# A change to a kernel

A Trainium2 kernel in raw Bass. Each change is traced through the code before it is run; then its result is given, and at the end why.

## The inputs

From the reference program:

~~~python
D_MODEL = 1024
BATCH = 1
SEQ = 256
DEPTH = 1
CHUNK = 64
N_ATTN_HEADS = 8
HEAD_DIM = 64
ATTN_WIDTH = N_ATTN_HEADS * HEAD_DIM
CONV_GROUPS = 8
CONV_WIDTH_CH = 512
CONV_K = 3
Q_BLOCK = 128
FFN_HIDDEN = int(math.ceil(8 * D_MODEL / 3 / 256) * 256)
RMS_EPS = 1e-6
_COLS = [ATTN_WIDTH, ATTN_WIDTH, ATTN_WIDTH, N_ATTN_HEADS,
         CONV_WIDTH_CH, CONV_WIDTH_CH, CONV_WIDTH_CH,
         D_MODEL, D_MODEL]
IN_COLS = sum(_COLS)
_SPLITS = list(np.cumsum(_COLS)[:-1])
MEM_LEN = 256
RET_HEADS = 4
RET_HEAD_DIM = 128
RET_WIDTH = RET_HEADS * RET_HEAD_DIM
DIFF_HEADS = 4
DIFF_HALF_DIM = 64
DIFF_V_DIM = 2 * DIFF_HALF_DIM
DIFF_WIDTH = DIFF_HEADS * DIFF_V_DIM
MIX_WIDTH = RET_WIDTH + DIFF_WIDTH
IN_COLS_2 = 4 * RET_WIDTH + 3 * DIFF_WIDTH
MEM_HEADS = 4
MEM_HEAD_DIM = D_MODEL // MEM_HEADS
D_FF = 2816
CHUNK_2 = 128
EPS = 1e-6
NEG_BIG = -1e30
_drawn_inputs = setup_inputs
def setup_inputs(seed=0):
    out = dict(first_inputs(seed))
    for name, value in second_inputs(seed + 1).items():
        if name != "x":
            out[name + "_2"] = value
    return out
def setup_inputs(seed=0):
    import zlib
    import numpy as np
    out = dict(_drawn_inputs(seed))
    spreads = {}
    factors = {'norm_ffn1_2': 8.0,
     'norm_mix_2': 4.164,
     'ret_norm_2': 8.0,
     'diff_q_norm_2': 8.0,
     'diff_k_norm_2': 8.0,
     'diff_norm_2': 64.0,
     'norm_mem_q_2': 8.0,
     'norm_mem_kv_2': 8.0,
     'mem_q_norm_2': 8.0,
     'mem_k_norm_2': 8.0,
     'norm_ffn2_2': 26.08,
     'norm_out_2': 8.384}
    for name, (base, spread) in spreads.items():
        noise = np.random.default_rng([zlib.crc32(name.encode()), seed]).standard_normal(out[name].shape)
        drawn = base * np.exp(spread * noise) if base else spread * noise
        out[name] = __import__('jax').numpy.asarray(drawn.astype(out[name].dtype))
    for name, factor in factors.items():
        out[name] = (out[name] * factor).astype(out[name].dtype)
    return out
~~~

## The kernel

This version passes the check below. Parts that the changes do not touch are left out, as marked.

~~~python
from contextlib import ExitStack
import concourse.bass as bass
from concourse import mybir
F32 = mybir.dt.float32
F32R = mybir.dt.float32r
ALU = mybir.AluOpType
ACT = mybir.ActivationFunctionType
AX = mybir.AxisListType.X
P = 128
T = 256
D = 1024
KD = D // P
# ... lines 13 to 32 left out
def through_banks(chunks, first=0):
    for i, c in enumerate(chunks):
# ... lines 35 to 49 left out
    return n + 1 if n < 7 else n
A_TOKX, A_F, A_LOGF, A_CUM = 0, 1, 2, 3
A_TOK2, A_DQ = 4, 5
A_DK = [6, 7]
# ... lines 54 to 60 stand in the diff
    with ExitStack() as ctx:
        def sb(name, shape, dt=F32):
            return ctx.enter_context(nc.sbuf_tensor(name, shape, dt))
        def sem(name):
            return ctx.enter_context(nc.semaphore(name))
# ... lines 66 to 68 left out
        x_T = sb("x_T", [P, KD, T])
        act_hi = sb("act_hi", [P, KD, T], F32R)
        act_lo = sb("act_lo", [P, KD, T], F32R)
        mix_hi = sb("mix_hi", [P, KD, T], F32R)
        mix_lo = sb("mix_lo", [P, KD, T], F32R)
        ffn_hi = sb("ffn_hi", [P, 2, T], F32R)
        ffn_lo = sb("ffn_lo", [P, 2, T], F32R)
        k_mem = sb("k_mem", [P, KD, T])
        v_mem = sb("v_mem", [P, 2, D])
# ... lines 78 to 81 left out
        tok = sb("tok", [P, 2])
        tok_mem = sb("tok_mem", [P, 2])
        sq_acc = sb("sq_acc", [P, 2, T])
        sq_tmp = sb("sq_tmp", [P, 2, T])
        h_sq = sb("h_sq", [P, 2, T])
        h_std = sb("h_std", [P, 2, T])
# ... lines 88 to 94 left out
        table = sb("table", [P, 8, T])
        par_rows = sb("par_rows", [P, P])
        par = sb("par", [P, P])
        first_rows = sb("first_rows", [KD, P])
        first_gain = sb("first_gain", [P, KD])
        wf = sb("wf", [P, KD, 8])
# ... lines 101 to 104 left out
        small = sb("small", [P, 160])
        eps_t = sb("eps_t", [P, 1])
        natural = gate[:, 0:8, :].rearrange("p a b -> p (a b)").rearrange("p (t d) -> p t d", t=2)
# ... lines 108 to 111 left out
        wf_hi = mix_hi[:, 0:4, :].rearrange("p a b -> p (a b)").rearrange("p (k n) -> p k n", k=KD)
        wf_lo = mix_lo[:, 0:4, :].rearrange("p a b -> p (a b)").rearrange("p (k n) -> p k n", k=KD)
# ... lines 114 to 116 left out
        k_flat = k_mem[:, :, :].rearrange("p a b -> p (a b)")
        z_T = k_flat[:, 0:4 * (T + 2)].rearrange("p (a t) -> p a t", a=4)
        y_T = k_flat[:, 1040:1040 + 2 * T].rearrange("p (a t) -> p a t", a=2)
        gate_c, gate_a = gate[:, 0:8, :], gate[:, 8:16, :]
# ... lines 121 to 126 stand in the diff
        rq_T, rk_T = gate[:, 8:12, :], gate[:, 12:16, :]
        rv_tok = [forget[:, 2 * t:2 * t + 2, :].rearrange("p a b -> p (a b)") for t in range(2)]
        a_T0 = gate[:, 0:4, :]
# ... lines 130 to 136 left out
        ident = const[:, C_ID:C_ID + P]
# ... lines 138 to 141 left out
        eps = eps_t[:, :]
        raw_k = L1[:, :, :].rearrange("p a b -> p (a b)").rearrange("p (t n) -> p t n", t=2)
        tok_std = small[:, 56:58]
        q_eps, q_f = small[:, 58:60], small[:, 60:68]
        k_eps, k_f = small[:, 68:70], small[:, 72:80]
        diff_eps, diffk_eps = small[:, 80:82], small[:, 82:84]
        diff_f, diffk_f = small[:, 84:100], small[:, 100:116]
# ... lines 149 to 154 stand in the diff
        pair = [b[:, :].rearrange("p (a t) -> p a t", a=2) for b in bank]
        quad = [b[:, :].rearrange("p (a t) -> p a t", a=4) for b in bank]
# ... lines 157 to 163 stand in the diff
        wf_landed, mem_landed, table_landed = sem("wf_landed"), sem("mem_landed"), sem("table_landed")
        landed = [sem(f"landed{i}") for i in range(RING)]
        hi_done, lo_done, used = sem("hi_done"), sem("lo_done"), sem("used")
# ... lines 167 to 171 left out
        x_turned, x_done = sem("x_turned"), sem("x_done")
        act_hi_done, act_lo_done = sem("act_hi_done"), sem("act_lo_done")
        sq_done, sum_done, std_done, rs_done = sem("sq_done"), sem("sum_done"), sem("std_done"), sem("rs_done")
# ... lines 175 to 194 left out
        silu_done, h_done = sem("silu_done"), sem("h_done")
        ffn_hi_done, ffn_lo_done = sem("ffn_hi_done"), sem("ffn_lo_done")
        lam_done, lamx_done = sem("lam_done"), sem("lamx_done")
# ... lines 198 to 204 stand in the diff
            engine.wait_ge(up_free_act if c in BY_ACT else up_free, FREED[c])
        def parameters(engine):
            engine.wait_ge(zeroed, 1)
            def rows(r, n, src, cols=P, at=0):
# ... lines 209 to 216 stand in the diff
            rows(DIFN, 1, a["diff_norm_2"])
            rows(MQN, 2, a["mem_q_norm_2"][0].rearrange("(k p) -> k p", p=P))
            rows(MKN, 2, a["mem_k_norm_2"][0].rearrange("(k p) -> k p", p=P))
# ... lines 220 to 226 left out
        def store(engine, t, j):
            cols = slice(512 * j, 512 * j + 512)
            engine.dma_start(out[0, P * t:P * t + P, cols], natural[:, t, cols]).then_inc(stored, 16)
        @block.sync
        def _(sp):
            def slot(c):
                return c % RING
            def free(c):
                if isinstance(c, int) and c < RING:
                    return
                sp.wait_ge(lo_done, c - RING + 1)
            def whole(c, w, col, place):
                free(c)
                sp.dma_start(stage[:, place, :].rearrange("p (k n) -> p k n", k=KD),
                             w.rearrange("(k p) n -> p k n", p=P)[:, :, bass.ds(col, 2 * P)]
                             ).then_inc(landed[place], 16)
            def rows(c, w, r, n, col, width, place):
                free(c)
                sp.dma_start(stage[:, place, :].rearrange("p (k n) -> p k n", k=n),
# ... lines 246 to 250 left out
            def feed_forward(base, w_g, g_col, w_u, u_col, w_d):
                whole(base, w_g, g_col, slot(base))
                whole(base + 1, w_u, u_col, slot(base + 1))
                with sp.Fori(0, PAIRS - 2) as t:
                    c = base + 2 + t * 3
                    whole(c, w_g, t * 256 + (g_col + 256), slot(base + 2))
                    rows(c + 1, w_d, t * 256, 2, 0, D, slot(base + 3))
# ... lines 258 to 261 left out
                for i in range(2):
                    rows(last - 1 + i, w_d, (PAIRS - 2 + i) * 256, 2, 0, D, slot(last - 1 + i))
            for t in range(2):
                sp.dma_start(natural[:, t, :], a["x"][0, t * P:t * P + P, :]).then_inc(x_landed, 16)
            wholes(Q, w_in, 0, 3)
            parameters(sp)
# ... lines 268 to 274 left out
            wholes(MEMV[0], a["mem_w_kv_2"][0], D, 3)
            feed_forward(FFN[1], a["ffn1_w1_2"][0], 0, a["ffn1_w3_2"][0], 0, a["ffn1_w2_2"][0])
            wholes(MEMV[3], a["mem_w_kv_2"][0], D + 3 * 256, 1)
            for c, col in ((DQ, 2048), (DK, 2560), (DV, 3072), (RQ, 0), (RK, 512), (RV, 1024), (RG, 1536)):
                wholes(c, w_in2, col, 2)
            for j in range(4):
                rows(OUT2 + j, a["w_out_2"][0], 512 if j < 2 else 0, 4, 512 * (j % 2), 512, slot(OUT2 + j))
# ... lines 282 to 287 stand in the diff
                store(sp, 0, j)
            sp.wait_ge(stored, 64)
        @block.tensor
        def _(pe):
# ... lines 292 to 299 left out
            def up_product(dst, place, hi, lo, ready=None, base=0):
                wh = w_hi[:, place, :].rearrange("p (k n) -> p k n", k=KD)
                wl = w_lo[:, place, :].rearrange("p (k n) -> p k n", k=KD)
                if ready is None:
                    for m in range(2):
                        for k in range(KD):
                            mm = three(dst[:, m, :], wh[:, k, m * P:m * P + P], wl[:, k, m * P:m * P + P],
                                       hi[:, k, :], lo[:, k, :], k == 0, k == KD - 1)
                else:
                    for k in range(KD):
                        pe.wait_ge(ready, base + k + 1)
                        for m in range(2):
                            mm = three(dst[:, m, :], wh[:, k, m * P:m * P + P], wl[:, k, m * P:m * P + P],
                                       hi[:, k, :], lo[:, k, :], k == 0 and m == 0, k == KD - 1, group=False)
                mm.then_inc(used, 1)
            def up(c, hi, lo, ready=None, base=0):
                up_bank(c)
                up_product(pair[UP + BANK[c]], c % RING, hi, lo, ready, base)
            def up_tok(c, hi, lo, ready=None):
                up_bank(c)
                wh = w_hi[:, c % RING, :].rearrange("p (k n) -> p k n", k=KD)
                wl = w_lo[:, c % RING, :].rearrange("p (k n) -> p k n", k=KD)
                for t in range(2):
                    for k in range(KD):
                        if ready is not None and t == 0:
                            pe.wait_ge(ready, k + 1)
                        xs = slice(t * P, t * P + P)
                        mm = three(pair[UP + BANK[c]][:, t, :], hi[:, k, xs], lo[:, k, xs],
                                   wh[:, k, :], wl[:, k, :], k == 0, k == KD - 1)
                mm.then_inc(used, 1)
            def sums(n):
                pe.wait_ge(sq_done, n + 1)
                if n:
                    pe.wait_ge(std_done, n)
# ... lines 334 to 340 stand in the diff
                        mm = pe.matmul(bank[SUM][:, t:t + 1], sq_acc[:, i, t * P:t * P + P], ones[:, 0:1],
                                       start=i == 0, stop=i == 1)
                mm.then_inc(sum_done, 1)
            def aux(n):
                if n:
                    pe.wait_ge(aux_free, n)
            def turn_rs(n, which, norm):
                pe.wait_ge(rs_done, made(norm))
                aux(n)
                pe.transpose(bank[AUX][:, 0:P], which[:, 0:P], ident)
                pe.transpose(bank[AUX][:, P:2 * P], which[:, P:T], ident).then_inc(aux_done, 1)
            def logits(g, first, bias):
# ... lines 353 to 356 left out
                for par_ in range(2):
                    dst = pair[ACC + b][:, par_, 0:nk]
                    mm = pe.matmul(dst, q_pad[:, par_, b, qt * P:qt * P + P], k_T[:, b, 0:nk],
                                   start=True, stop=not bias)
                    if bias:
                        mm = pe.matmul(dst, sel[:, 2 * b + par_, :], negc[:, 0:nk], start=False, stop=True)
                mm.then_inc(lg_done, 1)
            def down(c, place, hid_hi, hid_lo, first, done=None, cleared=None):
# ... lines 365 to 367 left out
                for m in range(KD):
                    if cleared is not None and m % 2 == 0:
                        pe.wait_ge(cleared, m // 2 + 1)
                    for k in range(2):
                        ms = slice(m * P, m * P + P)
                        mm = three(pair[ACC + m // 2][:, m % 2, :], wh[:, k, ms], wl[:, k, ms], hid_hi[:, k, :],
                                   hid_lo[:, k, :], first and k == 0 and m % 2 == 0, done is not None and k == 1,
                                   group=False)
                    if done is not None and m % 2 and m < KD - 1:
# ... lines 377 to 383 left out
            def feed_forward(f, prep, norm, extra=None):
# ... lines 385 to 389 left out
                def body(t, first):
# ... lines 391 to 396 left out
                    up_product(pair[AUX if first else UP], s[0], act_hi, act_lo)
# ... lines 398 to 402 left out
                    up_product(pair[UP + 1], s[2], act_hi, act_lo)
# ... lines 404 to 413 left out
            pe.transpose(bank[SUM][:, 0:KD], first_rows[:, :], ident[0:KD, 0:KD]).then_inc(gain_turned, 1)
            pe.wait_ge(x_landed, 32)
            for b in range(4):
                for m in range(2):
                    for t in range(2):
                        d0 = (2 * b + m) * P
                        mm = pe.transpose(pair[ACC + b][:, m, t * P:t * P + P], natural[:, t, d0:d0 + P], ident)
                mm.then_inc(x_turned, 1)
            for _ in range(9):
                pe.matmul(bank[AUX][:, 0:P], ident, ident, start=True, stop=True)
            up(Q, act_hi, act_lo, act_lo_done, 0)
            pe.wait_ge(const_landed, 16)
# ... lines 426 to 432 stand in the diff
            turn_rs(A_TOKX, rs, 0)
            pe.wait_ge(par_ready, 2)
            pe.matmul(bank[SUM][:, 0:2], ones, lam_p, start=True, stop=True).then_inc(lam_done, 1)
# ... lines 436 to 438 left out
            for k in range(KD):
                mm = three(bank[AUX][:, 0:T], wf_hi[:, k, :], wf_lo[:, k, :], act_hi[:, k, :], act_lo[:, k, :],
                           k == 0, k == KD - 1)
# ... lines 442 to 448 left out
            for t in range(2):
                mm = pe.transpose(bank[AUX][:, t * P:t * P + P], logf[:, t * P:t * P + P], ident)
# ... lines 451 to 453 left out
            pe.matmul(bank[AUX][:, 0:8], tri[:, 0:P], logf_tok[:, 0, :], start=True, stop=True)
            pe.matmul(bank[AUX][:, 8:16], tri[:, P:T], logf_tok[:, 0, :], start=True, stop=False)
            pe.matmul(bank[AUX][:, 8:16], tri[:, 0:P], logf_tok[:, 1, :], start=False, stop=True)
            pe.matmul(bank[AUX][0:8, T:2 * T], logf_tok[:, 0, :], tri, start=True, stop=False)
            pe.matmul(bank[AUX][0:8, T + P:2 * T], logf_tok[:, 1, :], tri[:, 0:P],
# ... lines 459 to 462 left out
            pe.wait_ge(x_done, 4)
# ... lines 464 to 472 left out
            def turn_probs(e, tile, src, maps, e0):
# ... lines 474 to 476 left out
                for i in range(4):
                    mm = pe.transpose(quad[ACC + (e - e0) % 4][:, i, :], src(maps + i), ident)
# ... lines 479 to 616 left out
            pe.wait_ge(at_done, 1)
# ... lines 618 to 655 left out
            def query_squares(h):
                pe.wait_ge(qsq_done, h + 1)
                if h % 2 == 0:
                    aux(A_QMEM[h // 2])
                for t in range(2):
                    for i in range(2):
                        mm = pe.matmul(bank[AUX][:, 2 * h + t:2 * h + t + 1], q_sq[h % 2][:, i, t * P:t * P + P],
# ... lines 663 to 672 left out
            def mem_turn(h):
                pe.wait_ge(p_done, 4 + h + 1)
                for k in range(2):
                    for t in range(2):
                        mm = pe.transpose(pair[TURN[h]][:, k, t * P:t * P + P],
                                          p_mem[:, 2 * h + t, k * P:k * P + P], ident)
# ... lines 679 to 691 left out
            def mem_output(h):
                pe.wait_ge(mixlo_done, 8 + 2 * h + 2)
                s = slice(2 * h, 2 * h + 2)
# ... lines 695 to 697 left out
            sums_by_token(7)
# ... lines 699 to 716 left out
            mem_values(2)
            mem_values(3)
            mem_output(2)
# ... lines 720 to 734 stand in the diff
            def hi(c, place=None):
                place = c % RING if place is None else place
                if isinstance(c, int):
# ... lines 738 to 740 left out
                    act.activation(w_hi[:, place, :], stage[:, place, :], copy).then_inc(hi_done, 1)
            def hi_in_loop(t, first):
# ... lines 743 to 745 left out
                act.activation(w_hi[:, place, :], stage[:, place, :], copy).then_inc(hi_done, 1)
            def gained(gains, col, pairs_done, after, blocks=range(KD)):
                for b in blocks:
                    act.wait_ge(x_done, pairs_done + b // 2 + 1)
                    if b == 0 and after:
                        act.wait_ge(used, after)
                    act.activation(act_hi[:, b, :], x_T[:, b, :], copy,
                                   scale=gains[:, col + b:col + b + 1]).then_inc(act_hi_done, 1)
            def warm(function):
                act.activation(small[:, 6:7], eps, function)
            def last_squares():
                act.activation(h_sq[:, :, :], x_T[:, KD - 2:KD, :], ACT.Square).then_inc(msq_done, 1)
            def deviation(n):
                act.wait_ge(sum_done, n + 1)
                if n:
                    act.wait_ge(rs_done, made(n - 1))
                act.activation(std[:, :], bank[SUM][:, 0:T], ACT.Sqrt, bias=eps, scale=1.0 / D).then_inc(std_done, 1)
            def result(c):
                act.wait_ge(used, c + 1)
                return pair[UP + BANK[c]]
            def scaled_tok(c, to, r):
                src = result(c)
                for t in range(2):
                    e = act.activation(to[t], src[:, t, :], copy, scale=r[:, t:t + 1])
                e.then_inc(up_free_act, 1)
            def keep_m(p, src):
                if p % 2:
                    act.activation((h_sq if p == 1 else h_std)[:, :, :], src, ACT.Square).then_inc(msq_done, 1)
                return act.activation(m_T[:, 2 * p:2 * p + 2, :], src, copy)
            def down_ready(f, p):
# ... lines 776 to 779 left out
                return pair[ACC + p]
            def exps(tile, L, nk):
                act.wait_ge(max_done, tile + 1)
                o = 8 * (tile % 2)
                for m in range(8):
                    e = act.activation(L[:, m, 0:nk], L[:, m, 0:nk], table_exp, bias=nmax[:, o + m:o + m + 1],
                                       accum_out=psum_[:, o + m:o + m + 1])
                e.then_inc(exp_done, 1)
            def feed_forward(f, extra=None):
# ... lines 789 to 792 left out
                def hidden_hi(t, i, after, to):
# ... lines 794 to 796 left out
                    act.activation(to, h_T, copy).then_inc(ffn_hi_done, 1)
# ... lines 798 to 814 left out
            act.dma_start(ident, a["consts"][:, C_ID:C_ID + P]).then_inc(ident_landed, 16)
# ... lines 816 to 827 left out
            act.activation(wf_hi[:, :, 0:8], wf[:, :, :], copy).then_inc(wf_hi_done, 1)
# ... lines 829 to 834 left out
            act.activation(lam_e, bank[SUM][:, 0:2], table_exp).then_inc(lamx_done, 1)
# ... lines 836 to 843 left out
            act.activation(fe[0:8, :], fe[0:8, :], ACT.Ln, bias=1.0).then_inc(fln_done, 1)
# ... lines 845 to 851 left out
            def conv_hi(b):
# ... lines 853 to 855 left out
                act.activation(mix_hi[:, b, :], y_T[:, b % 2, :], copy).then_inc(mixhi_done, 1)
            def keep_probs(e, to):
                act.wait_ge(tp_done, e + 1)
                act.activation(to, quad[ACC + (e if e < 6 else e - 6) % 4], copy).then_inc(tp_free, 1)
# ... lines 860 to 879 left out
            for b in range(4):
                act.wait_ge(pv_done, b + 1)
                act.activation(mix_hi[0:64, 4 + b, :], pair[ACC + b][0:64, 0, :], copy)
                act.activation(mix_hi[64:P, 4 + b, :], pair[ACC + b][64:P, 1, :], copy).then_inc(mixhi_done, 1)
# ... lines 884 to 892 left out
            for i in range(4):
# ... lines 894 to 896 left out
                act.activation(act_hi[:, 2 * i:2 * i + 2, :], gate_c[:, 2 * i:2 * i + 2, :], copy).then_inc(act_hi_done, 2)
# ... lines 898 to 900 left out
            def key_read(h):
# ... lines 902 to 906 left out
                act.activation(raw_k[:, :, s], src, copy).then_inc(up_free_act, 1)
            out1(0)
            hi(27)
            for b in range(KD):
# ... lines 911 to 913 left out
                act.activation(mix_hi[:, b, :], mem_T[:, b, :], copy,
                               scale=par[:, G_MEMKV + b:G_MEMKV + b + 1]).then_inc(mem_hi_done, 1)
            out1(1)
            hi(28)
            act.wait_ge(sum_done, 2)
            act.wait_ge(rs_done, 1)
            act.activation(tok_std, bank[SUM][:, 0:2], ACT.Sqrt, bias=eps, scale=1.0 / D).then_inc(std_done, 1)
# ... lines 921 to 943 left out
            def memory_keys():
                for h in range(4):
                    act.wait_ge(k_turned, h + 1)
                    for i in range(2):
                        e = act.activation(k_mem[:, 2 * h + i, :], pair[ACC + h][:, i, :], copy,
                                           scale=par[:, MKN + i:MKN + i + 1])
# ... lines 950 to 977 left out
            def diff_query(j):
                src = result(DQ + j)
                act.activation(q_sq[j][:, :, :], src, ACT.Square).then_inc(dqsq_done, 1)
# ... lines 981 to 985 left out
            def diff_key_squares(j):
                act.activation(k_sq[j], result(DK + j), ACT.Square).then_inc(ksq_done, 1)
# ... lines 988 to 994 left out
            def diff_keys(j):
                act.wait_ge(aux_done, A_DK[j] + 1)
                act.activation(k_T[:, 2 * j:2 * j + 2, :], pair[AUX], copy, scale=par[:, DKN:DKN + 1]).then_inc(aux_free, 1)
# ... lines 998 to 1035 left out
            def head_deviations(t, to, summed, done):
                act.wait_ge(summed, t + 1)
                s = to[:, 4 * t:4 * t + 4]
                act.activation(s, s, ACT.Sqrt, bias=eps, scale=1.0 / P).then_inc(done, 1)
# ... lines 1040 to 1047 left out
            def diff_hi(t):
# ... lines 1049 to 1051 left out
                act.activation(mix_hi[:, 4:8, t * P:t * P + P], quad[AUX], copy, scale=par[:, DIFN:DIFN + 1]).then_inc(dhi_done, 1)
# ... lines 1053 to 1074 left out
            for t in range(2):
                act.wait_ge(y_done, 4 + t + 1)
                act.activation(mix_hi[:, 0:4, t * P:t * P + P], rg_s[:, :, t * P:t * P + P], copy).then_inc(rhi_done, 1)
# ... lines 1078 to 1082 left out
            def query(h):
# ... lines 1084 to 1086 left out
                act.activation(q_sq[h % 2][:, :, :], src, ACT.Square).then_inc(qsq_done, 1)
                for i in range(2):
                    e = act.activation(mem_T[:, 2 * h + i, :], src[:, i, :], copy, scale=par[:, MQN + i:MQN + i + 1])
                e.then_inc(up_free_act, 1)
            def query_deviation(b):
                act.wait_ge(std_done, 8)
                act.wait_ge(aux_done, A_QMEM[b] + 1)
                for t in range(2):
                    s = slice(4 * b + t, 4 * b + 4, 2)
                    e = act.activation(q_f[:, s], bank[AUX][:, s], ACT.Sqrt, bias=q_eps[:, t:t + 1])
                e.then_inc(aux_free, 1)
            def mem_exps(h):
                act.wait_ge(max_done, 4 + h + 1)
                for t in range(2):
                    i = 2 * h + t
                    e = act.activation(p_mem[:, i, :], pair[SCORES[h]][:, t, :], table_exp, bias=nmax[:, i:i + 1],
                                       scale=q_f[:, i:i + 1], accum_out=psum_[:, i:i + 1])
                e.then_inc(exp_done, 1)
            def mem_out(h):
                act.wait_ge(tp_done, 9 + h + 1)
                act.activation(p_memT[:, h % 2, :, :], pair[TURN[h]], copy).then_inc(tp_free, 1)
            def mem_hi(h):
# ... lines 1109 to 1111 left out
                act.activation(mix_hi[:, 2 * h:2 * h + 2, :], pair[VALUES[h]], copy).then_inc(mixhi_done, 2)
            warm(ACT.Sqrt)
# ... lines 1114 to 1139 left out
            gained(par, G_FFN2, 20, MEMQ + 4)
            last_squares()
            hi(130)
            deviation(8)
            warm(ACT.Silu)
# ... lines 1145 to 1163 stand in the diff
        @block.vector
        def _(dve):
            steps = [0]
# ... lines 1167 to 1170 left out
            def over(r, n=2, p=slice(0, P)):
                return r[p, None, :].to_broadcast([p.stop - p.start, n, T])
# ... lines 1173 to 1182 left out
            def gained(gains, col, prep, blocks=range(KD)):
                for b in blocks:
                    dve.wait_ge(act_hi_done, 8 * prep + b + 1)
                    dve.scalar_tensor_tensor(act_lo[:, b, :], x_T[:, b, :], gains[:, col + b:col + b + 1],
                                             act_hi[:, b, :].bitcast(F32), ALU.mult, ALU.subtract
                                             ).then_inc(act_lo_done, 1)
            def factor(n, to):
                dve.wait_ge(std_done, n + 1)
                dve.reciprocal(to[:, :], std[:, :]).then_inc(rs_done, 1)
                dve.wait_ge(rs_done, made(n))
            def result(c):
                dve.wait_ge(used, c + 1)
                return pair[UP + BANK[c]]
            def scaled(c, to, r):
                dve.tensor_tensor(to, result(c), over(r), ALU.mult).then_inc(up_free, 1)
            def keep_tok(n, to):
                dve.wait_ge(aux_done, n + 1)
                dve.tensor_copy(to[:, :], bank[AUX][:, 0:2 * P:P]).then_inc(aux_free, 1)
                dve.wait_ge(aux_free, n + 1)
            def softmax_max(tile, L, nk):
                o = 8 * (tile % 2)
                dve.wait_ge(dve_step, steps[0])
                dve.tensor_reduce(nmax[:, o:o + 8], L[:, :, 0:nk], AX, ALU.max, negate=True).then_inc(max_done, 1)
# ... lines 1206 to 1210 left out
            def read_scores(g, first):
# ... lines 1212 to 1215 left out
                for i in range(2):
                    m = 2 * b + i
                    src = pair[ACC + b][:, i, 0:nk]
                    if first == 0:
                        ins = dve.scalar_tensor_tensor(L[:, m, :], src, c_tok[:, qt, m:m + 1],
                                                       causal[:, T - nk:T], ALU.add, ALU.add)
# ... lines 1222 to 1226 left out
            def feed_forward(f):
# ... lines 1228 to 1231 left out
                def up_part(t, i, chunk, to=ffn_lo[:, :, :], of=ffn_hi[:, :, :]):
                    n = f * PAIRS + i + 1
                    dve.wait_ge(used, t * 3 + (chunk + 1))
                    dve.tensor_tensor(u_s, pair[UP + 1], over(rs), ALU.mult).then_inc(up_free, 1)
# ... lines 1236 to 1264 left out
            def post_pair(p, col, n, count):
# ... lines 1266 to 1269 left out
                ins.then_inc(x_done, 1)
                dve.wait_ge(x_done, count + p + 1)
# ... lines 1272 to 1278 left out
            dve.tensor_copy(first_gain[:, :], bank[SUM][:, 0:KD]).then_inc(gain_done, 1)
            for b in range(4):
                dve.wait_ge(x_turned, b + 1)
                dve.tensor_copy(x_T[:, 2 * b:2 * b + 2, :], pair[ACC + b]).then_inc(x_done, 1)
            dve.wait_ge(x_done, 4)
# ... lines 1284 to 1302 left out
            dve.tensor_copy(par[:, :], bank[SUM][:, 0:P]).then_inc(par_ready, 1)
# ... lines 1304 to 1318 left out
            dve.tensor_tensor(fz[0:8, :], bank[AUX][0:8, 0:T], rs[0:8, :], ALU.mult).then_inc(aux_free, 1)
# ... lines 1320 to 1337 left out
            dve.tensor_scalar(negc[0:8, :], bank[AUX][0:8, T:2 * T], -1.0, None, ALU.mult).then_inc(aux_free, 1)
# ... lines 1339 to 1411 left out
            for j in range(2):
# ... lines 1413 to 1419 left out
                for i in range(2):
                    s = slice(4 * j + 2 * i, 4 * j + 2 * i + 2)
                    dve.tensor_tensor(gate_c[:, s, :], gate_c[:, s, :], gate_a[:, s, :], ALU.add).then_inc(merged, 1)
# ... lines 1423 to 1429 left out
            for b in range(4):
                dve.wait_ge(memt_turned, b + 1)
                dve.tensor_copy(mem_T[:, 2 * b:2 * b + 2, :], pair[ACC + b]).then_inc(memt_done, 1)
# ... lines 1433 to 1439 left out
            dve.wait_ge(std_done, 2)
            dve.scalar_tensor_tensor(k_eps, tok_std, EPS, tok_std, ALU.mult, ALU.mult).then_inc(keps_done, 1)
            dve.reciprocal(tok_mem[:, :], tok_std).then_inc(rs_done, 1)
# ... lines 1443 to 1465 left out
            def half_residual(f, count):
                for p in range(4):
                    src = down_ready(f, p)
                    xs = x_T[:, 2 * p:2 * p + 2, :]
                    dve.scalar_tensor_tensor(xs, src, 0.5, xs, ALU.mult, ALU.add).then_inc(x_done, 1)
                    dve.wait_ge(x_done, count + p + 1)
# ... lines 1472 to 1485 left out
            def diff_key_sums(j):
                dve.wait_ge(ksq_done, j + 1)
                dve.tensor_reduce(diffk_f[:, 8 * j:8 * j + 8], groups(k_sq[j]), AX, ALU.add).then_inc(ksum_done, 1)
# ... lines 1489 to 1531 left out
            for t in range(2):
# ... lines 1533 to 1535 left out
                dve.tensor_tensor(diff_n[:, t, :].rearrange("p (h e) -> p h e", h=4), quad[DIFF_OUT[t]],
                                  f[:, :, None].to_broadcast([P, 4, P]), ALU.mult).then_inc(dn_done, 1)
# ... lines 1538 to 1547 left out
            dve.tensor_tensor(a_T1, quad[ACC + 2], decay[:, :, 0:P], ALU.mult).then_inc(at_done, 1)
# ... lines 1549 to 1569 left out
            for t in range(2):
                dve.wait_ge(rt_done, t + 1)
                g = rg_s[:, :, t * P:t * P + P]
                dve.scalar_tensor_tensor(g, quad[UP + t], par[:, RETN:RETN + 1], g, ALU.mult, ALU.mult).then_inc(y_done, 1)
# ... lines 1574 to 1579 left out
            for p in range(4):
# ... lines 1581 to 1588 left out
                dve.tensor_tensor(xs, pair[ACC + p], xs, ALU.add).then_inc(x_done, 1)
                dve.wait_ge(x_done, 16 + p + 1)
                if p % 2:
                    gained(par, G_MEMQ, 5, range(2 * p - 2, 2 * p))
            gained(par, G_MEMQ, 5, range(6, KD))
# ... lines 1594 to 1596 left out
            def mem_max(h):
                dve.wait_ge(lg_done, 16 + h + 1)
                s = slice(2 * h, 2 * h + 2)
                then(dve.tensor_reduce(nmax[:, s], pair[SCORES[h]], AX, ALU.max, negate=True))
                dve.wait_ge(qf_done, h // 2 + 1)
                dve.tensor_tensor(nmax[:, s], nmax[:, s], q_f[:, s], ALU.mult).then_inc(max_done, 1)
            def mem_normal(h):
                dve.wait_ge(exp_done, 4 + h + 1)
                s = slice(2 * h, 2 * h + 2)
                then(dve.reciprocal(prec[:, s], psum_[:, s]))
                dve.tensor_tensor(p_mem[:, s, :], p_mem[:, s, :], prec[:, s, None].to_broadcast([P, 2, T]), ALU.mult
                                  ).then_inc(p_done, 1)
            def mem_lo(h):
                s = slice(2 * h, 2 * h + 2)
# ... lines 1611 to 1615 left out
            dve.wait_ge(sum_done, 8)
            dve.tensor_scalar(q_eps, bank[SUM][:, 0:2], T * EPS / D, T * EPS * EPS, ALU.mult, ALU.add).then_inc(std_done, 1)
# ... lines 1618 to 1636 left out
            for p in range(4):
# ... lines 1638 to 1641 left out
                xs = x_T[:, 2 * p:2 * p + 2, :]
                dve.tensor_tensor(xs, pair[ACC + p], xs, ALU.add).then_inc(x_done, 1)
                dve.wait_ge(x_done, 20 + p + 1)
                if p:
                    gained(par, G_FFN2, 6, range(2 * p - 2, 2 * p))
            gained(par, G_FFN2, 6, range(6, KD))
            lo(129)
            lo(130)
            factor(8, rs)
# ... lines 1651 to 1667 stand in the diff
            def then(ins):
                steps[0] += 1
                ins.then_inc(pool_step, 1)
                pool.wait_ge(pool_step, steps[0])
            def squares(n, src, ready, base, pairs=4, more=False):
                for p in range(pairs):
                    pool.wait_ge(ready, base + p + 1)
                    if p == 0 and n:
                        pool.wait_ge(sum_done, n)
                    s = src[:, 2 * p:2 * p + 2, :]
                    if p == 0:
                        then(pool.tensor_tensor(sq_acc[:, :, :], s, s, ALU.mult))
                        continue
                    then(pool.tensor_tensor(sq_tmp[:, :, :], s, s, ALU.mult))
                    ins = pool.tensor_tensor(sq_acc[:, :, :], sq_acc[:, :, :], sq_tmp[:, :, :], ALU.add)
                    if more or p < pairs - 1:
                        then(ins)
                    else:
                        ins.then_inc(sq_done, 1)
            def add_squares(count):
                pool.wait_ge(msq_done, count)
                pool.tensor_tensor(sq_acc[:, :, :], sq_acc[:, :, :], h_sq[:, :, :], ALU.add).then_inc(sq_done, 1)
            pool.memset(par_rows[:, :], 0.0).then_inc(zeroed, 1)
            pool.memset(small[:, :], 0.0).then_inc(zeroed, 1)
# ... lines 1692 to 1699 left out
            squares(0, x_T, x_done, 0)
# ... lines 1701 to 1704 left out
            squares(1, mem_T, memt_done, 0)
            def normalised(n, ready, base):
                k = 2 if n == 4 else 0
                for p in range(4):
                    if p % 2:
                        pool.wait_ge(msq_done, k + p // 2 + 1)
                        src = h_sq if p == 1 else h_std
                        ins = pool.tensor_tensor(sq_acc[:, :, :], sq_acc[:, :, :], src[:, :, :], ALU.add)
                        if p == 3:
                            ins.then_inc(sq_done, 1)
# ... lines 1715 to 1718 left out
                    if p == 0:
                        pool.wait_ge(sum_done, n)
                    s = m_T[:, 2 * p:2 * p + 2, :]
                    then(pool.tensor_tensor((sq_tmp if p else sq_acc)[:, :, :], s, s, ALU.mult))
                    if p:
                        then(pool.tensor_tensor(sq_acc[:, :, :], sq_acc[:, :, :], sq_tmp[:, :, :], ALU.add))
                pool.wait_ge(rs_done, n + 1)
                for p in range(4):
                    s = m_T[:, 2 * p:2 * p + 2, :]
                    pool.wait_ge(ready, base + p + 1)
                    pool.tensor_tensor(s, s, rs_post[:, None, :].to_broadcast([P, 2, T]), ALU.mult).then_inc(post_done, 1)
            normalised(2, up_free_act, FREED[OUT1] - 1)
            squares(3, x_T, x_done, 4)
# ... lines 1732 to 1739 left out
            squares(5, x_T, x_done, 8, 3, True)
            add_squares(5)
            pool.wait_ge(mem_lo_done, 8)
            pool.memset(q_pad[:, :, :, :], 0.0).then_inc(zeroed, 1)
            squares(6, x_T, x_done, 12)
# ... lines 1745 to 1751 stand in the diff
    q, k = np.arange(P)[:, None], np.arange(T)[None, :]
    tri = np.concatenate([i[:, None] <= i[None, :], np.ones((P, P))], 1)
    causal = np.where(P + q >= k, 0.0, -1e30)
    sel = (i[:, None, None] == np.arange(8)[None, :, None]) * np.ones((1, 1, P))
# ... lines 1756 to 1763 left out
def kernel(**inputs):
# ... lines 1765 to 1773 left out
    out = nc.dram_tensor("out_dram", (1, T, D), F32, kind="ExternalOutput").ap()
# ... lines 1775 to 1777 left out
~~~

## The check

Each version is built for the chip and then run in the instruction-level simulator with its race detector on. The run must end, and the outputs must be finite and agree with the reference within bounds. A version can fail by a data race, a semaphore race, a deadlock, NaN or inf, wrong values, a read of memory that it has not written, or a refusal by the build. The simulator fills memory that was never written with NaN and refuses most reads of bytes that still belong to an earlier tile.

## Change 1, to the kernel above

~~~diff
--- before.py
+++ after.py
@@ -54,7 +54,7 @@
 A_QMEM = [8, 9]
 A_BEFORE_FFN = [4, 4, 10]
 G_MIX_PRE, G_MIX_POST, G_FFN_PRE, G_FFN_POST = 0, 8, 16, 24
-G_FFN1, G_MIX2, G_MEMQ, G_MEMKV, G_FFN2, G_OUT = 32, 40, 48, 56, 64, 72
+G_FFN1, G_MIX2, G_MEMQ, G_MEMKV, G_FFN2 = 32, 40, 48, 56, 64
 CONV, RETN, DIFN, MQN, MKN, DQN, DKN, LAMQ, LAMK, BF = 80, 92, 93, 94, 96, 98, 99, 100, 101, 102
 C_ID, C_ONE, C_BD, C_TRI, C_CAUSAL, C_END = 0, 128, 256, 384, 640, 896
 def build(nc, a, out):
@@ -121,6 +121,7 @@
         m_T = gate[:, 8:16, :]
         g_s, silu, u_s, h_T = (gate[:, 2 * i:2 * i + 2, :] for i in range(4))
         sel = table[:, 0:4, :].rearrange("p a b -> p (a b)").rearrange("p (h m) -> p h m", h=8)
+        gain_rows = table[:, 0:4, :].rearrange("p a b -> p (a b)")
         alibi, decay = table[:, 0:4, :], table[:, 4:8, :]
         k_sq = [gate[:, 4 + 2 * j:6 + 2 * j, :] for j in range(2)]
         k_n = [gate[:, 2 * j:2 * j + 2, :] for j in range(2)]
@@ -149,6 +150,7 @@
         do_f = small[:, 116:124]
         ro_mean, ro_f = small[:, 124:132], small[:, 132:140]
         q_sq = [h_sq, h_std]
+        out_sq = small[:, 140:148]
         nmax, psum_, prec = small[:, 8:24], small[:, 24:40], small[:, 40:56]
         lam, lam_e, lam_p = small[:, 1:2], small[:, 2:4], small[:, 4:6]
         bank = [ctx.enter_context(nc.psum_tensor(f"bank{i}", [P, 512], F32)) for i in range(8)]
@@ -157,7 +159,7 @@
         UP, SUM, AUX, ACC = 0, 2, 3, 4
         SCORES, TURN, VALUES = (ACC, ACC + 1, UP, UP + 1), (ACC + 2, SUM, SUM, UP), (ACC + 3, AUX, AUX, UP + 1)
         DIFF_OUT, RET_OUT = (ACC + 3, SUM), (SUM, AUX)
-        back = [bank[i] for i in (0, 1, 3, 4)]
+        back = [pair[i] for i in (UP, UP + 1, AUX, ACC)]
         x_landed, const_landed, par_landed = sem("x_landed"), sem("const_landed"), sem("par_landed")
         ident_landed = sem("ident_landed")
         gain_landed, gain_turned, gain_done = sem("gain_landed"), sem("gain_turned"), sem("gain_done")
@@ -198,7 +200,9 @@
         sc_done, at_done, ro_done, rg_done = sem("sc_done"), sem("at_done"), sem("ro_done"), sem("rg_done")
         qsq_done, qf_done, outm_done = sem("qsq_done"), sem("qf_done"), sem("outm_done")
         dve_step, pool_step, act_step = sem("dve_step"), sem("pool_step"), sem("act_step")
-        res_done, res_turned, nat_done, stored = sem("res_done"), sem("res_turned"), [sem(f"nat_done{i}") for i in range(2)], sem("stored")
+        rows_landed, res_turned, res_sq_done = sem("rows_landed"), sem("res_turned"), sem("res_sq_done")
+        res_sum_done, res_gained, stored = sem("res_sum_done"), sem("res_gained"), sem("stored")
+        nat_done = [sem(f"nat_done{i}") for i in range(2)]
         block = ctx.enter_context(nc.Block())
         w_in, w_in2 = a["w_in"][0], a["w_in_2"][0]
         def wait_read(engine, c):
@@ -209,8 +213,7 @@
                 engine.dma_start(par_rows[r:r + n, at:at + cols], src).then_inc(par_landed, 16)
             for r, name in ((G_MIX_PRE, "norm_mix_pre"), (G_MIX_POST, "norm_mix_post"), (G_FFN_PRE, "norm_ffn_pre"),
                             (G_FFN_POST, "norm_ffn_post"), (G_FFN1, "norm_ffn1_2"), (G_MIX2, "norm_mix_2"),
-                            (G_MEMQ, "norm_mem_q_2"), (G_MEMKV, "norm_mem_kv_2"), (G_FFN2, "norm_ffn2_2"),
-                            (G_OUT, "norm_out_2")):
+                            (G_MEMQ, "norm_mem_q_2"), (G_MEMKV, "norm_mem_kv_2"), (G_FFN2, "norm_ffn2_2")):
                 rows(r, KD, a[name][0].rearrange("(k p) -> k p", p=P))
             rows(CONV, 12, a["conv_w"][0].rearrange("j (b p) -> (j b) p", p=P))
             rows(RETN, 1, a["ret_norm_2"])
@@ -282,6 +285,8 @@
             wholes(MEMQ, a["mem_w_q_2"][0], 0, 4)
             for j in range(4):
                 rows(OUTM + j, a["mem_w_o_2"][0], 256 * j, 2, 0, D, slot(OUTM + j))
+            sp.wait_ge(at_done, 1)
+            sp.dma_start(gain_rows, a["norm_out_2"][0:1, :].to_broadcast([P, D])).then_inc(rows_landed, 16)
             feed_forward(FFN[2], a["ffn2_w1_2"][0], 0, a["ffn2_w3_2"][0], 0, a["ffn2_w2_2"][0])
             for j in range(2):
                 sp.wait_ge(nat_done[0], j + 1)
@@ -334,7 +339,7 @@
                 pe.matmul(bank[SUM][:, 0:T], ones, sq_acc[:, 0, :], start=True, stop=False)
                 pe.matmul(bank[SUM][:, 0:T], ones, sq_acc[:, 1, :], start=False, stop=True).then_inc(sum_done, 1)
             def sums_by_token(n):
-                pe.wait_ge(sq_done, n + 1 if n < 9 else 12)
+                pe.wait_ge(sq_done, n + 1)
                 pe.wait_ge(std_done, n)
                 for t in range(2):
                     for i in range(2):
@@ -426,7 +431,7 @@
             pe.wait_ge(gain_done, 1)
             sums(0)
             up(Q + 1, act_hi, act_lo)
-            pe.wait_ge(par_landed, 16 * 24)
+            pe.wait_ge(par_landed, 16 * 23)
             pe.wait_ge(std_done, 1)
             pe.transpose(bank[SUM][:, 0:P], par_rows[:, :], ident).then_inc(par_turned, 1)
             up(K, act_hi, act_lo)
@@ -720,15 +725,12 @@
             mem_output(3)
             feed_forward(2, 6, 8)
             wait_read(pe, CHUNKS - 3)
-            for j in range(2):
-                for m in range(4):
-                    pe.wait_ge(res_done, 4 * j + m + 1)
+            for p in range(4):
+                pe.wait_ge(x_done, 24 + p + 1)
+                for m in range(2):
                     for t in range(2):
-                        mm = pe.transpose(back[2 * j + t][:, m * P:m * P + P], m_T[:, 4 * j + m, t * P:t * P + P], ident)
-                if j == 0:
-                    mm.then_inc(res_turned, 1)
-            mm.then_inc(res_turned, 1)
-            sums_by_token(9)
+                        mm = pe.transpose(back[p][:, t, m * P:m * P + P], x_T[:, 2 * p + m, t * P:t * P + P], ident)
+                mm.then_inc(res_turned, 1)
         @block.scalar
         def _(act):
             copy, table_exp = ACT.Copy, ACT.Exp
@@ -1145,19 +1147,19 @@
             hi(131)
             feed_forward(2)
             warm(ACT.Sqrt)
-            for b in range(KD):
-                act.wait_ge(x_done, 24 + b // 2 + 1)
-                if b in (4, 6):
-                    act.activation((h_std if b == 4 else h_sq)[:, :, :], x_T[:, b:b + 2, :], ACT.Square
-                                   ).then_inc(qsq_done, 1)
-                act.activation(m_T[:, b, :], x_T[:, b, :], copy, scale=par[:, G_OUT + b:G_OUT + b + 1]).then_inc(res_done, 1)
-            act.wait_ge(sum_done, 10)
-            act.activation(tok_std, bank[SUM][:, 0:2], ACT.Sqrt, bias=eps, scale=1.0 / D).then_inc(std_done, 1)
+            for p in range(4):
+                act.wait_ge(res_turned, p + 1)
+                for t in range(2):
+                    i = 2 * p + t
+                    e = act.activation(m_T[:, i, :], back[p][:, t, :], ACT.Square, accum_out=out_sq[:, i:i + 1])
+                e.then_inc(res_sq_done, 1)
+            act.wait_ge(res_sum_done, 1)
+            act.activation(tok_std, tok_std, ACT.Sqrt, bias=eps, scale=1.0 / D).then_inc(std_done, 1)
             act.wait_ge(rs_done, made(9))
+            act.wait_ge(res_gained, 4)
             for j in range(2):
-                act.wait_ge(res_turned, j + 1)
-                act.activation(natural[:, 0, 512 * j:512 * j + 512], back[2 * j][:, :], copy, scale=tok[:, 0:1]
-                               ).then_inc(nat_done[0], 1)
+                s = natural[:, 0, 512 * j:512 * j + 512]
+                act.activation(s, s, copy, scale=tok[:, 0:1]).then_inc(nat_done[0], 1)
             for j in range(2):
                 act.wait_ge(nat_done[1], j + 1)
                 store(act, 1, j)
@@ -1651,17 +1653,24 @@
             lo(131)
             feed_forward(2)
             half_residual(2, 24)
-            for i, squares in enumerate((h_std, h_sq)):
-                dve.wait_ge(sq_done, 10 + i)
-                dve.wait_ge(qsq_done, 5 + i)
-                dve.tensor_tensor(sq_acc[:, :, :], sq_acc[:, :, :], squares[:, :, :], ALU.add).then_inc(sq_done, 1)
+            dve.wait_ge(rows_landed, 16)
+            def result_gained(p):
+                dve.wait_ge(res_sq_done, p + 1)
+                s = slice(2 * p * P, 2 * p * P + 2 * P)
+                dve.tensor_tensor(natural[:, :, s], back[p], gain_rows[:, None, s].to_broadcast([P, 2, 2 * P]), ALU.mult
+                                  ).then_inc(res_gained, 1)
+            for p in range(3):
+                result_gained(p)
+            dve.wait_ge(res_sq_done, 4)
+            dve.tensor_reduce(tok_std, out_sq.rearrange("p (q t) -> p t q", t=2), AX, ALU.add).then_inc(res_sum_done, 1)
+            result_gained(3)
             dve.wait_ge(std_done, 10)
             dve.reciprocal(tok[:, :], tok_std).then_inc(rs_done, 1)
             dve.wait_ge(rs_done, made(9))
+            dve.wait_ge(res_gained, 4)
             for j in range(2):
-                dve.wait_ge(res_turned, j + 1)
-                dve.tensor_scalar(natural[:, 1, 512 * j:512 * j + 512], back[2 * j + 1][:, :], tok[:, 1:2], None, ALU.mult
-                                  ).then_inc(nat_done[1], 1)
+                s = natural[:, 1, 512 * j:512 * j + 512]
+                dve.tensor_scalar(s, s, tok[:, 1:2], None, ALU.mult).then_inc(nat_done[1], 1)
         @block.gpsimd
         def _(pool):
             steps = [0]
@@ -1745,7 +1754,6 @@
             squares(7, x_T, x_done, 16)
             squares(8, x_T, x_done, 20, 3, True)
             add_squares(6)
-            squares(9, x_T, x_done, 24, 2)
 def constants():
     import numpy as np
     i = np.arange(P)
~~~

### Trace

1. Hunks in order.
   - G_OUT goes from the constants.
   - `gain_rows` is a [P,1024] view of `table[:, 0:4, :]`, the bytes of `sel` and `alibi`.
   - `out_sq` is `small[:, 140:148]`.
   - `back` becomes `pair` views of banks 0, 1, 3, 4.
   - `res_done` goes; `rows_landed`, `res_sq_done`, `res_sum_done` and `res_gained` come.
   - `parameters` loses the norm_out_2 row.
   - SP gains a broadcast DMA after `at_done`.
   - `sums_by_token` waits on n + 1; `par_landed` is awaited at 16 * 23.
   - The PE tail transposes x_T per pair, and `sums_by_token(9)` goes.
   - The ACT tail squares the PSUM blocks with `accum_out`, then scales `natural` in place.
   - The DVE tail multiplies by the gain, reduces the squares and scales half 1.
   - Pool loses `squares(9, ...)`.

2. Parameter count. The loop of names had ten entries and now has nine; each `rows` call adds 16. One call fewer takes 24 to 23, so `pe.wait_ge(par_landed, 16 * 23)` is exactly the full total. Rows 72 to 79 of `par_rows` are no longer loaded, but `pool.memset(par_rows[:, :], 0.0)` fills them, and the engine waits `zeroed` before the loads. The transpose therefore reads zeros, not NaN. The printed readers of columns 72 to 79 were the removed G_OUT activations. Other waits on `par_landed`, if any, are in omitted lines.

3. Can the gain DMA overwrite live table data? SP waits `at_done` 1, whose printed increment is DVE's `dve.tensor_tensor(a_T1, quad[ACC + 2], decay[:, :, 0:P], ALU.mult).then_inc(at_done, 1)`. That reads `decay`, slots 4:8; the DMA writes slots 0:4. `sel` is read by PE in `logits` with bias, for the first block's attention; those matmuls feed scores that DVE consumed much earlier. `alibi` serves the differential attention, whose output DVE normalises into `diff_n` before a_T1. The Trainium skill's PSUM page calls the VectorE queue strict FIFO, so completion of a_T1 covers DVE's earlier reads. The direct `alibi` read itself stands in omitted lines, as do any further aliases of `table`; no printed line reads slots 0:4 later except the new gain product.

4. Can that SP wait block the ring? Before it come the loads of MEMQ and OUTM; after it, FFN[2]. a_T1 needs retention queries and keys, whose weights DQ through RG were queued earlier. The producer of `at_done` needs none of the FFN[2] chunks, so no cycle forms.

5. DMA shapes. `a["norm_out_2"][0:1, :]` is [1,1024], since the old code took `[0]` and split it into 8 × 128. Broadcast gives [128,1024], equal to the destination, contiguous per partition. Repeating a source is allowed; the destination names each element once. DVE awaits `rows_landed` 16, the full increment, before its first gain read.

6. PE tail. p=0 waits `x_done` 25 and writes bank 0; p=1 waits 26, bank 1; p=2 waits 27, bank 3; p=3 waits 28, bank 4. `half_residual(2, 24)` increments once per pair and ends at 28. Each wait covers the x_T blocks 2p and 2p+1 being read. Is a bank still read by another engine? DVE reads bank 4 only at residual p=0, finished at count 25, well before 28. Banks 5 to 7 are not targets, so residual p=1 on bank 5 can overlap PE on bank 0. Banks 0, 1 and 3 held FFN products consumed to make the hidden values; the final down product depends on them and its first pair precedes count 25. Free.

7. Placement. For p=3, m=1, t=1 the transpose puts tokens 128:256 of dims 896:1024 at `back[3][:, 1, 128:256]`. A pair is [P,2,256], so `back[p][:, t, :]` is 256 dims of token half t. `natural[:, :, s]` with s = 768:1024 is also [P,2,256], and the gain slice broadcasts over t. Layout agrees. The product has one PSUM input and one SBUF tensor, legal on VectorE.

8. ACT squares. ACT waits `res_turned` p + 1; PE increments it once per pair, on the fourth transpose, and matmuls complete in order. Output `m_T[:, i, :]` is gate slot 8+i, with i = 2p+t up to 7. `out_sq[:, i:i+1]` reaches column 147 of 160; the printed views end at 140. DVE reads `back[p]` only after `res_sq_done` p + 1, signalled by the t=1 activation on a FIFO engine, so ACT and DVE do not meet in one bank. ACT may be on bank 1 while DVE is on bank 0.

9. Does DVE's early write to `natural`, gate slots 0:8, hit FFN scratch `g_s, silu, u_s, h_T`? It follows ACT's first tail square, hence ACT's earlier h_T reads, and DVE's own uses. It also follows the final down product through `x_done`. The printed Pool lines do not use slots 0:8 here. `m_T` does not overlap `natural`.

10. The sum. After `res_sq_done` 4, `out_sq.rearrange("p (q t) -> p t q", t=2)` is [P,2,4], reduced to [P,2]: column 2q+t joins the four quarters of half t. ACT waits `res_sum_done` 1, then takes sqrt(sum/1024 + eps) in place. This is the same mean square, taken before the gain as before.

11. Counts. `deviation(8)` follows the eighth `std_done` increment and makes 9; the tail makes 10, which DVE awaits. `made(9)` is 9, and the single tail reciprocal keeps that total. `sq_done` reaches 9 at `add_squares(6)`, enough for `sums(8)`; `sums_by_token(7)` gets 8 from either form. Removed Pool and PE work had its consumers removed too.

12. Finish. ACT waits rs_done and `res_gained` 4, then scales half 0; DVE also waits `res_gained` 4, so its same-engine read after write has a semaphore, and scales half 1. The two halves are disjoint. Stores wait `nat_done` j + 1 on separate semaphores. The wait chain PE → ACT → DVE → ACT → DVE → ACT has no back edge: `result_gained(3)` needs only `res_sq_done` 4.

13. No fault was followed to failure. The riskiest access is the gain DMA over `alibi`; `sp.wait_ge(at_done, 1)` orders it behind the differential scores. The remaining doubt lies in omitted aliases of `table` and `small`. A pass is forecast.

Verdict before the run: it passes the check (chance of passing: 86 in 100).

### Result

The version passed the check.

## Why change 1 passed

A near version failed with a data race:

~~~text
RaceCondition: Single-core race (core 0)
READ(small) without proper synchronization with prior op WRITE(small) which is DVE instruction #602, but this READ is only synchronized with DVE instructions through #598.
Prior Instruction I-7753 : DVE TensorReduce wait:S[res_sq_done]>=4 out=[dt.float32@small_set+56:[[160, 128], [1, 2]]] in=[dt.float32@small_set+140:[[160, 128], [1, 2], [2, 4]]] op=AluOpType.add axis=AxisListType.X  update:S[res_sum_done]++1
Current Instruction I-7757 : DVE Reciprocal wait:S[std_done]>=9 out=[dt.float32@tok_set:[[2, 128], [1, 2]]] in=[dt.float32@small_set+56:[[160, 128], [1, 2]]]  update:S[rs_done]++1
~~~

From that version to this one:

~~~diff
--- before.py
+++ after.py
@@ -1665,5 +1665,5 @@
             dve.tensor_reduce(tok_std, out_sq.rearrange("p (q t) -> p t q", t=2), AX, ALU.add).then_inc(res_sum_done, 1)
             result_gained(3)
-            dve.wait_ge(std_done, 9)
+            dve.wait_ge(std_done, 10)
             dve.reciprocal(tok[:, :], tok_std).then_inc(rs_done, 1)
             dve.wait_ge(rs_done, made(9))
~~~

The fragile place is `tok_std`, now written twice in the tail: DVE's `tensor_reduce` puts the sums there, and ACT takes the square root in place. DVE's `reciprocal` must see the second write. ACT holds on `act.wait_ge(res_sum_done, 1)`, which only the reduce raises, then increments `std_done`. `deviation(8)` leaves that semaphore at 9, since `factor(8, rs)` waits for 9; the tail square root makes 10. So `dve.wait_ge(std_done, 10)` passes only after reduce and root, and orders both writes before the read.

The near version differs only there, with 9. That value was already there from `deviation(8)`, so the wait proved nothing about the tail. The message names the pair: TensorReduce I-7753, DVE #602, writing `small_set+56`, and Reciprocal I-7757 reading it, synchronised only through #598. ACT's in-place root is likewise unordered with the read; the message does not name that pair.

The rule comes from the message, and the Trainium skill's VectorE page agrees: the DRAIN does not make a same-engine read after write safe. With 9, a chip could take the reciprocal of sums without the root; not run.

The trace in hindsight. The forecast was right. Step 11 decided it: "makes 9; the tail makes 10, which DVE awaits". Recounted, `sums(n)` and `deviation(n)` agree with nine increments before the tail, and `made(9)` is 9. Step 10 placed the reduce and the in-place root, and step 12 the chain through `res_sum_done`, though no step spelled out the reduce-to-reciprocal order on DVE. Steps 2 and 3 left waits and aliases of `table` to left-out lines, and step 13 extends that to `small`; the clean run reports no race there in the simulator. Step 13 named the gain DMA as riskiest, while the near version broke at `std_done`.

To carry over. When a tail reduces into a buffer that another engine then rewrites in place, count the semaphore's earlier increments and check that the final reader's wait value can be reached only by the last writer, even where the first writer is on the reader's own engine.
